# A change to a kernel

A Trainium2 kernel in raw Bass. Each change is traced through the code before it is run; then its result is given, and at the end why.

## The inputs

From the reference program:

~~~python
D_MODEL = 1024
BATCH = 1
SEQ = 128
DEPTH = 2
DEC_BATCH = 1
DEC_SEQ = 512
PAST_LEN = 128
GRID_W = 64
N_BRANCH = 4
BRANCH_W = 256
CONV_W = 3
GQA_HEADS = 4
GQA_KV_HEADS = 2
GQA_GROUP = GQA_HEADS // GQA_KV_HEADS
GQA_HEAD_DIM = 64
RET_HEADS = 4
RET_KEY_DIM = 64
RET_VAL_DIM = 64
RET_CHUNK = 128
DIFF_HEADS = 4
DIFF_HEAD_DIM = 32
Q_BLOCK = 128
ROPE_THETA = 10000.0
EPS = 1e-6
GQA_Q_W = GQA_HEADS * GQA_HEAD_DIM
GQA_KV_W = GQA_KV_HEADS * GQA_HEAD_DIM
RET_QK_W = RET_HEADS * RET_KEY_DIM
RET_V_W = RET_HEADS * RET_VAL_DIM
DIFF_QK_W = DIFF_HEADS * 2 * DIFF_HEAD_DIM
DIFF_V_W = DIFF_HEADS * 2 * DIFF_HEAD_DIM
IN_WIDTHS = (
    BRANCH_W, BRANCH_W, BRANCH_W, BRANCH_W,
    GQA_Q_W, GQA_KV_W, GQA_KV_W, BRANCH_W,
    RET_QK_W, RET_QK_W, RET_V_W, BRANCH_W,
    DIFF_QK_W, DIFF_QK_W, DIFF_V_W, BRANCH_W,
)
IN_W = sum(IN_WIDTHS)
kernel_name = "hybrid_prefix_diffusion_step"
~~~

The reference program's inputs, by name, type and shape:

~~~text
x_prompt: float32 [1, 128, 1024]
x_sample: float32 [1, 512, 1024]
cache_gqa_k: float32 [1, 2, 128, 2, 64]
cache_gqa_v: float32 [1, 2, 128, 2, 64]
cache_diff_k: float32 [1, 2, 128, 4, 2, 32]
cache_diff_v: float32 [1, 2, 128, 4, 64]
state_ret: float32 [1, 2, 2, 4, 64, 64]
c: float32 [1, 1024]
c_ctx: float32 [1024]
w_ada: float32 [2, 1024, 3072]
b_ada: float32 [2, 3072]
norm_gain: float32 [2, 1024]
w_in: float32 [2, 1024, 3840]
conv_w: float32 [2, 3, 256]
gqa_q_gain: float32 [2, 64]
gqa_k_gain: float32 [2, 64]
ret_decay: float32 [2, 2, 4]
diff_lambda: float32 [2, 4, 32]
diff_norm_gain: float32 [2, 64]
w_branch: float32 [2, 4, 256, 1024]
w_mgate: float32 [2, 1024, 4096]
w_out: float32 [2, 1024, 1024]
final_gain: float32 [1024]
~~~

## The kernel

This version passes the check below. Parts that the changes do not touch are left out, as marked.

~~~python
import math
from contextlib import ExitStack
import concourse.bass as bass
import concourse.mybir as mybir
from concourse.alu_op_type import AluOpType as ALU
ACT = mybir.ActivationFunctionType
AX = mybir.AxisListType
F32 = mybir.dt.float32
F32R = mybir.dt.float32r
P = 128
DM = 1024
KT = DM // P
DEPTH = 2
NT = 5
TOK = NT * P
HALF = TOK // 2
GRID_W = 64
RAW = 2
EARLY = 6
EARLY_SLOTS = [2, 3, 4, 5, 1]
CW = 256
WK = KT + 2
EPS = 1e-6
KEYS = 5 * P
CTX_KEYS = 5
O_SCALE = 2.0 ** -30
LAMBDA_INIT = [0.8 - 0.6 * math.exp(-0.3 * l) for l in range(DEPTH)]
A_BG, A_CG, A_IN, A_GATE = 0, 256, 512, 768
B_Q, B_KV, B_GATE = 1024, 1280, 1536
C_Q, C_K, C_V, C_GATE = 1792, 2048, 2304, 2560
D_Q, D_K, D_V, D_GATE = 2816, 3072, 3328, 3584
R_GAIN, R_BADA, R_CONV, R_CTX, R_C, R_END = 0, 16, 64, 76, 84, 92
C_ID, C_ONE, C_RF, C_GF, C_RB, C_GB, C_POS, C_HALF, C_END = 0, 128, 256, 384, 512, 640, 768, 772, 780
ROPE_B, ROPE_D = 4 * 2 * 64, 4 * 2 * 32
class Step:
    def __init__(self, kind, l=0, br="", t=0, h=0, n=0, kt=0, what="", part=0, comps=(), src="", col=0, branch=None,
                 c=0, blk=0, half=0, j=0, pi=0, dest="", b=0, k=0, q=0, of=None):
        self.of = of
        self.kind, self.l, self.br, self.t, self.h, self.n, self.kt = kind, l, br, t, h, n, kt
        self.what, self.part, self.comps, self.src, self.col, self.branch = what, part, comps, src, col, branch
        self.c, self.blk, self.half, self.j, self.pi, self.dest, self.b, self.k, self.q = c, blk, half, j, pi, dest, b, k, q
def spread(main, side):
    out, at = [], 0
    for i, m in enumerate(main):
        out += m
        upto = (i + 1) * len(side) // len(main)
        for s in side[at:upto]:
            out += s
        at = upto
    return out
def staged(rows):
    n = max(g for g, _, _ in rows) + 1
    out = [[] for _ in range(n)]
    for g, _, steps in sorted(rows, key=lambda r: (r[0], r[1])):
        out[g] += steps
    return out
def key_groups(l, br):
    rows = []
    for i, kt in enumerate([0, CTX_KEYS, 1, 2, 3, 4]):
        rows.append((i, 5, [Step("cat", l=l, br=br, what="k", kt=kt)]))
        rows.append((i + 1, 0, [Step("turn", l=l, br=br, what="k", kt=kt)]))
    return staged(rows)
# ... lines 63 to 114 left out
def make_plan():
    plan = []
    n_chunk = [0]
    def chunk(l, src, col, branch=None):
        c = Step("load", l=l, n=n_chunk[0], src=src, col=col, branch=branch)
        n_chunk[0] += 1
        return c
    def pieces(c):
        return [Step("split", l=c.l, n=c.n, part=i, of=c) for i in range(4 if c.branch is None else 5)]
    order = [0, 4, 1, 5, 2, 6, 3, 7]
    early = [Step("asplit", l=0, c=c, q=1) for c in order]
    later = [(l, g, kh) for l, g in ((0, 4), (0, 5), (1, 0), (1, 1), (1, 2), (1, 3), (1, 4), (1, 5)) for kh in range(2)]
    for l in range(DEPTH):
        phases = []
        def ysplits(br):
            return [Step("ysplit", l=l, br=br, half=h) for h in range(2)]
        def tok(src, col, dest):
            c = chunk(l, src, col)
            return c, [[Step("ztok", l=l, n=c.n, t=t, dest=dest)] for t in range(NT)]
# ... lines 134 to 148 left out
        def feat(col, dest):
            c = chunk(l, "w_in", col)
            return c, [[Step("zfeat", l=l, n=c.n, blk=b, half=h, dest=dest)] for b in range(2) for h in range(2)]
        def gates(i, pi, q):
            c = chunk(l, "w_mgate", i * DM + q * CW, branch=i)
            return c, [[Step("gate", l=l, n=c.n, blk=b, half=h),
                        Step("branch", l=l, n=c.n, blk=b, half=h, j=2 * q + b, pi=pi)]
                       for b in range(2) for h in range(2)]
        p1 = wide("w_in", (D_K, "dk"), (D_Q, "dq"), 0) if l else [tok("w_in", D_K, "dk"), tok("w_in", D_Q, "dq")]
# ... lines 158 to 167 left out
        def units(ch):
            out = []
            for c, us in ch:
                for k, u in enumerate(us):
                    out += [[("chunk", c, 2, 1)] * (k == 0) + [Step("pass", l=l, n=c.n, q=0, of=u[0])], [Step("pass", l=l, n=c.n, q=1, of=u[0])], u]
            return out
        def pair(two):
            (ck, _), (cq, _) = two
            k, q = units(two[:1]), units(two[1:])
            k[0][0], q[0] = ("chunk", ck, 1, 1), q[0][1:]
            q[9] = [("chunk", cq, 1, 1)] + q[9]
            kt, qt = ([sum(x[3 * t:3 * t + 3], []) for t in range(NT)] for x in (k, q))
            out = [kt[0]]
            for t in range(NT - 1):
                out += [kt[t + 1], qt[t]]
            return out + [qt[NT - 1]]
        body = []
        flat = lambda groups: [s for g in groups for s in g]
        if l == 0:
            def quarter(j):
                return [Step("adat", l=0, c=order[2 * j + 1]), Step("scales", l=0, part=j), Step("hquarter", l=0, part=j)]
            for i, c in enumerate(order):
                body += [p1[0][0]] * (i == 6) + [early[i]]
                body += [Step("hstat", l=0, t=i - 1)] * (i in (1, 2)) + [Step("xscale", l=0, t=i - 2)] * (i in (2, 3))
                body += [Step("hturn", l=0, t=0)] * (i == 3)
                if i % 2:
                    body += [Step("adat", l=0, c=order[i - 1])]
                elif i:
                    body += quarter(i // 2 - 1)
                if i == 7:
                    first = pieces(p1[0][0])
                    for piece in first:
                        piece.k = 1
                    body += first + [Step("lowpart", of=first[p]) for p in (0, 1)]
                body += [Step("hearly", l=0, t=1)] * (i == 4)
                body += [Step("ada", l=0, c=c, of=early[i])]
            body += [Step("xfirst", l=0, t=t) for t in (2, 3, 4)] + [*quarter(3), Step("lowpart", of=first[2]), Step("lowpart", of=first[3]), Step("hturn", l=0, t=1), Step("hstat", l=0, t=2), Step("xscale", l=0, t=2)]
        if l == 0:
            for i, unit in enumerate(pair(p1)):
                body += unit
                if i in (1, 3, 5):
                    t = 2 + i // 2
                    body += [Step("hturn", l=l, t=t)] + [Step("hstat", l=l, t=t + 1), Step("xscale", l=l, t=t + 1)] * (t + 1 < NT)
        else:
            for i in range(NT + 1):
                body += flat(p1[3 * i:3 * i + 3])
                if i < 3:
                    body += [Step("xscale", l=l, t=4)] * (i == 1) + [Step("hturn", l=l, t=2 + i)]
        body += [Step("decays")] * (l == 0)
        u = units(pa)
# ... lines 218 to 237 left out
        for i, t, part in ((0, NT - 2, 1), (1, NT - 1, 0), (5, NT - 1, 1)):
# ... lines 239 to 303 left out
def number(plan):
# ... lines 305 to 307 left out
    raw_total = [0] * EARLY
    chunk_used, first_piece = {}, {}
    pieces_of, es_turn, head_to, qslot_sc, last_big = {}, {}, {}, {}, {}
    raws, comb_of, v_tiles, z_tiles = {}, {}, {}, {}
    for s in plan:
        k = s.kind
        s.before = dict(n)
        if k in ("load", "asplit"):
            s.slot = EARLY_SLOTS[n["asplit"] % 5] if s.q == 1 else n["raw"] % RAW
            s.last = raws.get(s.slot)
            raws[s.slot] = s
            raw_total[s.slot] += 32 if k == "load" and s.branch is not None else 16
            s.raw_target = raw_total[s.slot]
            n["raw"] += s.q != 1
            if k == "asplit":
                s.a = n["asplit"]
                n["asplit"] += 1
        if k == "split":
            s.rows = (2 * s.part, 2 * s.part + 2)
            s.used = chunk_used.get(s.n - 2)
            n["pieces"] += 1
# ... lines 329 to 380 left out
        if k == "branch":
            s.tg = n["tg"] - 1
            if s.pi == 0:
                n["mod"] = n["tg"]
        if k in ("turn", "pt", "hturn", "rturn") and not (k == "turn" and s.br == "B" and s.what == "q"):
            s.tp = n["tp"]
            s.tp_h = n["hturn"]
            n["tp"] += 1
        if k == "hturn":
            n["hturn"] += 1
        if k in ("pv", "oturn", "yturn", "delta", "rout", "adat") or (k == "turn" and s.br == "B" and s.what == "q"):
            s.to = n["to"]
            n["to"] += 1
        if k in ("map", "rscore"):
            s.sc = n["sc"]
            s.sc_exp, s.sc_sm = n["exps"], n["rscore"]
            n["sc"] += 1
            if k == "map":
                s.map = n["maps"]
# ... lines 400 to 483 left out
        if s.kind in ("hstat", "ystat"):
# ... lines 485 to 488 left out
def build(nc, t_in, t_out, x_mid, gate_rows):
    plan = make_plan()
    ctx = ExitStack()
    with ctx:
        def sb(name, shape, dt=F32):
            return ctx.enter_context(nc.sbuf_tensor(name, shape, dt))
        def bank(name, cols=512):
            return ctx.enter_context(nc.psum_tensor(name, [P, cols], F32))
        def sem(name):
            return ctx.enter_context(nc.semaphore(name))
# ... lines 499 to 520 left out
        cst = sb("cst", [P, 256])
# ... lines 522 to 546 left out
        ident, ones = cst[:, 0:P], cst[:, P:2 * P]
        E, PT, CAT = 0, 4 * TOK, 6 * TOK
        catb = work[:, CAT:CAT + 1024]
        x_res = [za[:, 0:2, :].rearrange("p a b -> p (a b)"), za[:, 2:4, :].rearrange("p a b -> p (a b)"),
                 zv[:, 0:4, :].rearrange("p a b -> p (a b)"), work[:, E:E + 1024],
                 work[:, E + 1024:E + 2048]]
# ... lines 553 to 555 left out
        x_scaled = lambda l, t: mflat[:, (t % 2) * DM:(t % 2 + 1) * DM] if l else x_res[t]
        def raw_slot(i):
            return w_raw[:, i, 0:KT, :] if i < RAW else early_raw[:, i - RAW, :, :] if i < 5 else mflat[:, 0:KT * CW].rearrange("p (k n) -> p k n", k=KT)
        def ada_half(s):
            return raw_slot(s.slot).rearrange("p (a b) n -> p a (b n)", b=2)
        def raw_rows(s):
            a, b = s.rows
            return raw_slot(s.of.slot)[:, a:b, :] if b <= KT else w_raw[:, s.of.slot, a:b, :]
# ... lines 564 to 578 left out
        G = [bank("G0"), bank("G1")]
        BK = bank("BK")
        S = bank("S", 1024)
        TP = bank("TP", 1024)
        TO = bank("TO")
        raw_in = [sem(f"raw_in{i}") for i in range(EARLY)]
        small_in = sem("small_in")
        tables_in, cols_ready, tanh_done, cond_ready = sem("tables_in"), sem("cols_ready"), sem("tanh_done"), sem("cond_ready")
        ada_used, ada_added = sem("ada_used"), sem("ada_added")
# ... lines 588 to 590 left out
        x_in, xr_in = [sem(f"x_in{t}") for t in range(NT)], sem("xr_in")
        state_in, gain_in = sem("state_in"), sem("gain_in")
        hi_done, lo_done = sem("hi_done"), sem("lo_done")
        big_done, big_evac, out_evac = sem("big_done"), sem("big_evac"), sem("out_evac")
        bk_done, bk_evac, tg_used = sem("bk_done"), sem("bk_evac"), sem("tg_used")
        tp_done, tp_evac, h_half = sem("tp_done"), sem("tp_evac"), sem("h_half")
# ... lines 597 to 601 left out
        hh_done, hl_done = sem("hh_done"), sem("hl_done")
        hq_act, hq_dve, hq_hi = sem("hq_act"), sem("hq_dve"), sem("hq_hi")
        y_ready, yh_done, yl_done = sem("y_ready"), sem("yh_done"), sem("yl_done")
        mh_done, ml_done = sem("mh_done"), sem("ml_done")
        onorm_done = sem("onorm_done")
        kdec_done, qdec_done, scan_done = sem("kdec_done"), sem("qdec_done"), sem("scan_done")
        gate_out, gate_in = sem("gate_out"), sem("gate_in")
        x_added, x_new, stored, cache_out = sem("x_added"), sem("x_new"), [sem(f"stored{t}") for t in range(NT)], sem("cache_out")
        y_stored = sem("y_stored")
        dve_step, act_step = sem("dve_step"), sem("act_step")
        setup_act, setup_dve, setup_pe, mod_done = sem("setup_act"), sem("setup_dve"), sem("setup_pe"), sem("mod_done")
        vec_done = sem("vec_done")
        x_tile = lambda l, t: (x_mid[t * P:(t + 1) * P, :] if l else
                               t_in["x_prompt"][0] if t == 0 else t_in["x_sample"][0, (t - 1) * P:t * P, :])
        y_tile = lambda t: t_out["y_prompt"][0] if t == 0 else t_out["y_sample"][0, (t - 1) * P:t * P, :]
        x_mid_tile = lambda t: x_mid[t * P:(t + 1) * P, :]
        vec_index = {}
        for s in plan:
            if s.kind == "vec" and s.part == 1 and (s.br, s.t) != ("D", 0):
                vec_index[(s.l, s.br, s.t)] = len(vec_index) + 1
        on_index, yt_index = {}, {}
        for s in plan:
            if s.kind == "onorm" and s.part == 1:
                on_index[(s.l, s.br, s.t)] = len(on_index) + 1
            if s.kind == "yturn":
                yt_index[(s.l, s.br, s.t)] = len(yt_index) + 1
        def raw_chunk(s):
            w = t_in["w_ada" if s.kind == "asplit" else s.src][s.l]
            col = s.c * CW if s.kind == "asplit" else s.col
            return w[:, col:col + CW].rearrange("(k p) c -> p k c", p=P)
        block = ctx.enter_context(nc.Block())
        @block.sync
        def _(sp):
            sp.dma_start(table[R_CTX:R_C, :], t_in["c_ctx"].rearrange("(r c) -> r c", c=P)).then_inc(tables_in, 16)
            sp.dma_start(table[R_C:R_END, :], t_in["c"].rearrange("b (r c) -> (b r) c", c=P)).then_inc(tables_in, 16)
            sp.dma_start(cst[:, :], t_in["consts"][:, 0:256]).then_inc(tables_in, 16)
            sp.dma_start(table[R_GAIN:R_BADA, :], t_in["norm_gain"].rearrange("l (r c) -> (l r) c", c=P)).then_inc(tables_in, 16)
            sp.dma_start(table[R_BADA:R_CONV, :], t_in["b_ada"].rearrange("l (r c) -> (l r) c", c=P)).then_inc(tables_in, 16)
            sp.dma_start(table[R_CONV:R_CTX, :], t_in["conv_w"].rearrange("l k (r c) -> (l k r) c", c=P)).then_inc(tables_in, 16)
            sp.dma_start(small[:, :], t_in["consts"][:, C_HALF:C_END]).then_inc(small_in, 16)
            for s in plan:
                if s.kind in ("load", "asplit"):
                    if s.last and s.last.kind == "load":
                        sp.wait_ge(lo_done, s.last.last_piece)
                    elif s.last and s.last.q == 1:
                        sp.wait_ge(ada_used, s.last.a + 1)
                    elif s.last:
                        sp.wait_ge(ada_added, s.last.last_use)
                    if s.kind == "asplit" and s.q == 0:
                        sp.dma_start(ada_half(s), t_in["w_ada"][s.l][4 * P * s.half:4 * P * (s.half + 1), 512 * s.c:512 * s.c + 512]
                                     .rearrange("(k p) c -> p k c", p=P)).then_inc(raw_in[s.slot], 16)
                        continue
                    sp.dma_start(raw_slot(s.slot), raw_chunk(s)).then_inc(raw_in[s.slot], 16)
                    if s.kind == "load" and s.branch is not None:
                        q = (s.col % DM)
                        sp.dma_start(w_raw[:, s.slot, KT:WK, :],
                                     t_in["w_branch"][s.l, s.branch][:, q:q + CW].rearrange("(k p) c -> p k c", p=P)
                                     ).then_inc(raw_in[s.slot], 16)
                    if s.kind == "load" and s.n == 1:
                        sp.dma_start(shape_c, t_in["consts"][:, C_RF:C_HALF]).then_inc(consts_in, 16)
                        sp.dma_start(lg[:, :, :, :].rearrange("p l a h -> p (l a h)"),
                                      t_in["ret_decay"].rearrange("l a h -> (l a h)").partition_broadcast(P)).then_inc(params_in, 16)
                        sp.dma_start(rb[:, 0:256], t_in["diff_lambda"].rearrange("l a d -> (l a d)").partition_broadcast(P)).then_inc(params_in, 16)
                        sp.dma_start(qk_gain[:, :, 0, :], t_in["gqa_q_gain"].partition_broadcast(P)).then_inc(params_in, 16)
                        sp.dma_start(qk_gain[:, :, 1, :], t_in["gqa_k_gain"].partition_broadcast(P)).then_inc(params_in, 16)
                        sp.dma_start(d_gain[:, :, :], t_in["diff_norm_gain"].partition_broadcast(P)).then_inc(params_in, 16)
                        sp.dma_start(rope_b[:, :, :, :], t_in["rope_b"].rearrange("p (t a n) -> p t a n", t=4, a=2)).then_inc(consts_in, 16)
                        sp.dma_start(rope_d[:, :, :, :], t_in["rope_d"].rearrange("p (t a n) -> p t a n", t=4, a=2)).then_inc(consts_in, 16)
                if s.kind == "ynorm":
                    sp.wait_ge(x_new, 2 * s.t + s.part + 1)
                    half = slice(512 * s.part, 512 * s.part + 512)
                    sp.dma_start(y_tile(s.t)[:, half], x_res[s.t][:, half]).then_inc(y_stored, 16)
            sp.wait_ge(y_stored, 32 * NT)
        @block.gpsimd
        def _(pool):
            for t in range(2):
                pool.dma_start(x_res[t], x_tile(0, t)).then_inc(x_in[t], 16)
            pool.wait_ge(small_in, 16)
            for s in plan:
                if s.kind == "xfirst":
                    pool.wait_ge(ada_used, s.before["ada"])
                    pool.dma_start(x_res[s.t], x_tile(0, s.t)).then_inc(x_in[s.t], 16)
                if s.kind == "hstat":
                    if s.t == (0 if s.l else 2):
                        if s.l > 0:
                            pool.wait_ge(to_done, s.before["to"])
                        pool.dma_start(kc[:, :], t_in["cache_diff_k"][0, s.l].rearrange("t h c d -> t (h c d)")).then_inc(cache_in, 16)
                        pool.dma_start(zv[:, NT, :], t_in["cache_diff_v"][0, s.l].rearrange("t h d -> t (h d)")).then_inc(cache_in, 16)
                if s.kind == "ztok" and s.t == 0:
                    if s.dest in ("dk", "dv"):
                        pool.wait_ge(big_evac, s.before["big_act"] + 1)
# ... lines 693 to 703 left out
                    if s.dest == "ck":
                        pool.wait_ge(tp_done, s.before["tp"])
                        pool.wait_ge(to_done, s.before["to"])
                        for d, (c, p0) in enumerate([(0, 0), (3, 64)]):
# ... lines 708 to 725 left out
                if s.kind == "gate_out":
                    pool.wait_ge(to_evac, s.before["to"])
                    pool.wait_ge(as_evac, s.before["adas"])
                    pool.wait_ge(tp_evac, s.before["tp"])
                    pool.wait_ge(cache_out, 16 * 6 * (s.l + 1))
                    for c in range(2):
                        pool.dma_start(gate_rows[s.l, c].rearrange("(k p) -> p k", p=P), mod[:, s.l, 2 * KT:3 * KT, c],
                                       allow_slow_non_contiguous=True).then_inc(gate_out, 16)
                if s.kind == "xload":
                    pool.wait_ge(big_done, s.before["big"])
                    if s.l > 0:
                        pool.wait_ge(stored[s.t], 16 * s.l)
                    pool.dma_start(x_res[s.t], x_tile(s.l, s.t)).then_inc(xr_in, 16)
                if s.kind == "gate_in":
                    pool.wait_ge(big_done, s.before["big"])
                    pool.wait_ge(gate_out, 32 * (s.l + 1))
                    pool.dma_start(gate_bc[:, s.c, :], gate_rows[s.l, s.c].partition_broadcast(P)).then_inc(gate_in, 16)
# ... lines 743 to 749 left out
                if s.kind == "xout":
                    pool.wait_ge(x_added, s.before["out"])
                    pool.dma_start(x_mid_tile(s.t), x_res[s.t]).then_inc(stored[s.t], 16)
            for t in range(NT):
                pool.wait_ge(stored[t], 16 * (DEPTH - 1))
# ... lines 755 to 770 left out
        def cat_source(s):
            if s.what == "k":
                return kc[:, :] if s.kt == 0 else za[:, 0 if s.kt == CTX_KEYS else s.kt, 256:512]
            return za[:, s.t, 128 * s.part:128 * s.part + 128] if s.br == "D" else za[:, s.t, 0:256]
        def cat_tile(s):
            return s.t if s.what == "q" else 0 if s.kt == CTX_KEYS else s.kt
        def e_slot(i):
            return work[:, E + i * TOK:E + (i + 1) * TOK]
        def p_slot(m):
            at = (PT, PT + TOK, E + 2 * TOK, E + 3 * TOK)[m.p_slot] + m.p_at
            return work[:, at:at + (P if m.t == 0 else TOK)]
        def y_source(br):
            return merged[:, 2:4, :] if br == "A" else gy[:, :, :]
        A_SLOT = {"bg": 0, "cg": 2, "in": 4, "agate": 6}
        @block.scalar
        def _(act):
            steps = [0]
            def after(ins):
                steps[0] += 1
                ins.then_inc(act_step, 1)
                act.wait_ge(act_step, steps[0])
            act.wait_ge(cols_ready, 1)
            nc.scalar.activation(tanh_c, cols[:, R_CTX:R_END], ACT.Tanh, scale=0.5).then_inc(tanh_done, 1)
            for s in plan:
# ... lines 795 to 805 left out
                            nc.scalar.activation(dq[:, s.l, :, d], lg[:, s.l, d, :], ACT.Exp, scale=pos[:, d:d + 1])
                            nc.scalar.activation(dk[:, s.l, :, d], lg[:, s.l, d, :], ACT.Exp, scale=pos[:, 2 + d:3 + d])
                            nc.scalar.activation(cd[64 * d:64 * d + 64, s.l, :], lg[64 * d:64 * d + 64, s.l, d, :], ACT.Exp, scale=float(P))
                    if i >= 2:
                        act.wait_ge(mask_done, i - 1)
                    for d in range(2):
                        nc.scalar.activation(decay[:, P * (2 * (i % 2) + d):P * (2 * (i % 2) + d + 1)],
                                             rel[:, 2 * d, :], ACT.Exp, scale=lg[:, s.l, d, s.h:s.h + 1]).then_inc(mask_exp, 1)
                if k == "split":
                    act.wait_ge(raw_in[s.of.slot], s.of.raw_target)
                    if s.n >= 2:
                        for done, count in zip((big_done, bk_done), s.used):
                            if count:
                                act.wait_ge(done, count)
                    a, b = s.rows
                    nc.scalar.activation(w_hi[:, s.n % 2, a:b, :], raw_rows(s), ACT.Copy).then_inc(hi_done, 1)
                elif k == "hstat":
                    if s.l == 0:
                        act.wait_ge(x_in[s.t], 16)
                        if s.t:
                            act.wait_ge(sq_done, s.t)
                        nc.scalar.activation(squares, x_res[s.t], ACT.Square, accum_out=ssum[:, s.t:s.t + 1]).then_inc(sq_done, 1)
                elif k == "square":
                    act.wait_ge(x_added, s.of.before["out"] + 1)
                    act.wait_ge(yl_done, s.before["ysplit"])
                    act.wait_ge(sq_done, NT + s.before["square"])
# ... lines 832 to 834 left out
                elif k == "hquarter":
# ... lines 836 to 838 left out
                    nc.scalar.activation(hf[0][:, 2 * j * P:(2 * j + 1) * P], TP[:, j * P:(j + 1) * P], ACT.Identity,
                                         scale=gs[:, 2 * j, 0:1], bias=mod[:, 0, 2 * j, 0:1]).then_inc(tp_evac if j == 3 else hq_act, 1)
                    if j == 3:
                        act.wait_ge(tp_evac, 1)
                        act.wait_ge(h_half, 1)
                    else:
# ... lines 845 to 848 left out
                elif k == "hturn" and (s.l, s.t) != (0, 0):
                    act.wait_ge(mod_done, s.l + 4)
                    act.wait_ge(tp_done, s.tp + 1)
                    done = s.l * NT + s.t
                    if done >= 2:
                        act.wait_ge(hl_done, done - 1)
                    if s.l > 0:
                        act.wait_ge(ml_done, NT * s.l)
                    c = 0 if s.t == 0 else 1
                    turned = S if (s.l, s.t) == (0, 1) else TP
                    for kt in range(4):
                        ins = nc.scalar.activation(hf[s.t % 2][:, kt * P:(kt + 1) * P], turned[:, kt * P:(kt + 1) * P], ACT.Identity,
                                                   scale=gs[:, kt, c:c + 1], bias=mod[:, s.l, kt, c:c + 1])
                    ins.then_inc(tp_evac, 1)
                    act.wait_ge(tp_evac, s.tp + 1)
                    act.wait_ge(h_half, done + 1)
                    if s.big0:
                        act.wait_ge(big_done, s.big0)
                    nc.scalar.activation(h_hi[:, :, s.t * P:(s.t + 1) * P], hf[s.t % 2].rearrange("p (k n) -> p k n", k=KT),
                                         ACT.Copy).then_inc(hh_done, 1)
                elif k in ("ztok", "zfeat", "gate"):
                    g = G[s.bank]
                    if k == "ztok" and s.first:
                        if s.dest in ("bkv", "ck"):
                            act.wait_ge(to_done, s.before["to"])
                            act.wait_ge(cat_lo, s.before["cat"])
                            act.wait_ge(cache_out, 16 * (6 * s.l + (2 if s.dest == "bkv" else 4)))
                    if k == "ztok" and s.dest in ("dk", "dq", "dv"):
                        if s.l > 0:
                            act.wait_ge(stored[2 if s.dest == "dv" else min(s.t // 2, 1)], 16 * s.l)
# ... lines 879 to 882 left out
                    if k == "gate" or s.dest in ("gate", "agate"):
                        if s.tg >= 2:
                            act.wait_ge(tg_used, s.tg - 1)
                    act.wait_ge(big_done, s.big + 1)
                    if k == "ztok":
                        t = s.t
# ... lines 889 to 926 left out
                elif k == "turn":
                    act.wait_ge(tp_done, s.tp + 1)
                    if s.what == "k":
                        act.wait_ge(sc_done, s.before["sc"])
                        m = 8 if s.br == "D" else 4
                        nc.scalar.activation(k_stack[:, 0:m, s.kt * P:(s.kt + 1) * P], TP[:, 0:m * P].rearrange("p (m n) -> p m n", m=m),
                                             ACT.Copy).then_inc(tp_evac, 1)
                    else:
                        act.wait_ge(sc_done, s.q_free)
                        nc.scalar.activation(q_stack[:, s.qs % 2, :, :], TP[:, 0:512].rearrange("p (m n) -> p m n", m=4),
                                             ACT.Copy).then_inc(tp_evac, 1)
                elif k == "map":
                    if s.l > 0 and (s.br, s.t, s.h) == ("D", 0, 0):
# ... lines 940 to 954 left out
                elif k == "pt":
                    n = P if s.t == 0 else TOK
                    act.wait_ge(tp_done, s.tp + 1)
                    if s.pt_free:
                        act.wait_ge(to_done, s.pt_free)
                    nc.scalar.activation(p_slot(s), TP[:, 0:n], ACT.Copy).then_inc(tp_evac, 1)
                elif k == "rturn":
                    act.wait_ge(to_done, s.before["to"])
                    act.wait_ge(tp_done, s.tp + 1)
                    nc.scalar.activation(rt, TP[:, :].rearrange("p (k n) -> p k n", k=8), ACT.Copy).then_inc(tp_evac, 1)
                elif k == "ysplit":
                    if s.br == "A":
# ... lines 967 to 972 left out
                elif k == "msplit":
                    act.wait_ge(tg_used, s.before["tg"])
                    act.wait_ge(big_done, s.before["big"])
                    t = slice(s.t * P, (s.t + 1) * P)
                    nc.scalar.activation(h_hi[:, :, t], merged[:, :, t], ACT.Copy).then_inc(mh_done, 1)
        @block.vector
        def _(dve):
            steps = [0]
            def after(*ins):
                for i in ins:
                    i.then_inc(dve_step, 1)
                steps[0] += len(ins)
                dve.wait_ge(dve_step, steps[0])
            V = nc.vector
            def ask_rstd(s, src, m, width, scratch, eps=EPS):
                after(V.tensor_tensor(scratch, src, src, ALU.mult))
                dve.wait_ge(pow_done, s.pow - 1)
                after(V.tensor_reduce(msq[:, 0:m], scratch, AX.X, ALU.add))
                V.tensor_scalar(st[:, 0:m], msq[:, 0:m], 1.0 / width, eps, ALU.mult, ALU.add).then_inc(pow_ask, 1)
# ... lines 992 to 998 left out
            after(V.scalar_tensor_tensor(out=both, in0=tanh_c.rearrange("p (c k) -> p c k", c=2), scalar=1.0,
                                         in1=cols[:, R_CTX:R_END].rearrange("p (c k) -> p c k", c=2), op0=ALU.add, op1=ALU.mult))
            V.tensor_scalar(cond, cond, 0.5, None, ALU.mult).then_inc(cond_ready, 1)
            lgf = lg[:, :, :, :].rearrange("p l a h -> p (l a h)")
            lam = rb[:, 0:256].rearrange("p (l a b d) -> p l a b d", l=DEPTH, a=2, b=2)
            for s in plan:
# ... lines 1005 to 1028 left out
                if k == "lowpart":
                    s = s.of
                    a, b = s.rows
                    dve.wait_ge(hi_done, s.piece)
                    V.tensor_tensor(w_lo[:, s.n % 2, a:b, :], raw_rows(s), w_hi[:, s.n % 2, a:b, :].bitcast(F32), ALU.subtract).then_inc(lo_done, 1)
                if k == "ada":
                    dve.wait_ge(ada_used, s.a + 1)
                    dve.wait_ge(to_done, s.before["to"])
                    V.tensor_copy(ada_rows[:, :], BK[:, 0:CW]).then_inc(bk_evac, 1)
                elif k == "adat":
                    dve.wait_ge(to_done, s.to + 1)
# ... lines 1040 to 1043 left out
                elif k == "adav":
                    dve.wait_ge(raw_in[s.of.slot], s.of.raw_target)
                    if s.half == 0 and s.part == 0:
                        dve.wait_ge(as_done, s.before["adas"])
# ... lines 1048 to 1051 left out
                    for c in range(2):
                        w = cond[:, 4 * s.half + s.part, c:c + 1]
                        if s.half == 0 and s.part == 0:
                            V.tensor_scalar(ada_sum[:, c, :], row, w, None, ALU.mult).then_inc(ada_added, 1)
                        else:
                            V.scalar_tensor_tensor(out=ada_sum[:, c, :], in0=row, scalar=w, in1=ada_sum[:, c, :],
# ... lines 1058 to 1081 left out
                elif k == "xscale":
# ... lines 1083 to 1085 left out
                    if s.l > 0:
                        dve.wait_ge(ml_done, NT * s.l)
                        dve.wait_ge(mh_done, NT * s.l)
                    V.tensor_scalar(x_scaled(s.l, s.t), x_res[s.t], rs[:, s.t:s.t + 1], None, ALU.mult).then_inc(xs_done, 1)
                elif k == "hquarter":
                    j = s.part
# ... lines 1092 to 1104 left out
                elif k == "hturn" and (s.l, s.t) != (0, 0):
                    dve.wait_ge(tp_done, s.tp + 1)
                    dve.wait_ge(mod_done, s.l + 4)
                    done = s.l * NT + s.t
                    if done >= 2:
                        dve.wait_ge(hh_done, done - 1)
                        dve.wait_ge(hl_done, done - 1)
                    c = 0 if s.t == 0 else 1
                    turned = S if (s.l, s.t) == (0, 1) else TP
                    for kt in range(4, KT):
                        ins = V.tensor_scalar(hf[s.t % 2][:, kt * P:(kt + 1) * P], turned[:, kt * P:(kt + 1) * P], gs[:, kt, c:c + 1],
                                              mod[:, s.l, kt, c:c + 1], ALU.mult, ALU.add)
                    ins.then_inc(h_half, 1)
                    dve.wait_ge(hh_done, done + 1)
                    V.tensor_tensor(h_lo[:, :, s.t * P:(s.t + 1) * P], hf[s.t % 2].rearrange("p (k n) -> p k n", k=KT),
                                    h_hi[:, :, s.t * P:(s.t + 1) * P].bitcast(F32), ALU.subtract).then_inc(hl_done, 1)
                elif k == "zfeat" and s.dest in ("gate", "agate"):
                    half = slice(s.half * HALF, (s.half + 1) * HALF)
                    dst = gy[:, s.blk, half] if s.dest == "gate" else merged[:, A_SLOT[s.dest] + s.blk, half]
                    dve.wait_ge(big_evac, s.before["big_act"] + 1)
                    V.scalar_tensor_tensor(out=dst, in0=tg[:, s.tg % 2, :], scalar=1.0, in1=dst, op0=ALU.add,
                                           op1=ALU.mult).then_inc(tg_used, 1)
                elif k == "branch":
                    half = slice(s.half * HALF, (s.half + 1) * HALF)
                    dve.wait_ge(bk_done, s.bk + 1)
                    dve.wait_ge(big_evac, s.before["big_act"])
# ... lines 1131 to 1200 left out
                elif k == "map":
                    dve.wait_ge(sc_done, s.sc + 1)
                    col, n = s.es % 8, len(s.comps)
                    if s.t == 0:
                        V.tensor_reduce(neg_max[:, col:col + n], S[:, :].rearrange("p (a n) -> p a n", a=2)[:, 0:n, 0:P], AX.X, ALU.max,
                                        negate=True).then_inc(max_ready, 1)
                    else:
                        V.tensor_reduce(neg_max[:, col:col + 1], S[:, :].rearrange("p (a n) -> p a n", a=2)[:, :, 0:HALF], AX.XY, ALU.max,
                                        negate=True).then_inc(max_ready, 1)
                elif k == "comb":
                    col, n = s.es % 8, P if s.t == 0 else TOK
                    inv = e_inv[:, s.t % 2, s.h, :]
                    dve.wait_ge(exp_done, s.exps)
                    if s.br == "B":
                        after(V.reciprocal(inv[:, 0:1], e_sum[:, col:col + 1]))
                        V.tensor_scalar(e_slot(s.e_at[0])[:, 0:n], e_slot(s.e_at[0])[:, 0:n], inv[:, 0:1], None, ALU.mult).then_inc(comb_done, 1)
                        continue
                    r = ratio[:, s.h:s.h + 1]
# ... lines 1219 to 1270 left out
                elif k == "delta":
                    dve.wait_ge(tp_done, s.before["tp"])
                    dve.wait_ge(to_done, s.to + 1)
                    src = TO[:, 0:256].rearrange("p (h n) -> p h n", h=4)
# ... lines 1275 to 1294 left out
                elif k == "qdecay":
                    dve.wait_ge(tp_done, s.before["tp"])
                    x = za[:, s.t, 0:256].rearrange("p (h d) -> p h d", h=4).unsqueeze(2).broadcast_to([P, 4, 2, 64])
                    V.tensor_tensor(catb[:, 0:512].rearrange("p (h a d) -> p h a d", h=4, a=2), x,
# ... lines 1299 to 1312 left out
                elif k == "out":
                    dve.wait_ge(big_done, s.big + 1)
                    dve.wait_ge(xr_in, 16 * NT * (s.l + 1))
                    dve.wait_ge(gate_in, 32 * (s.l + 1))
# ... lines 1317 to 1322 left out
                    dve.wait_ge(out_evac, s.before["out"] + 1)
                    V.tensor_tensor(x_res[s.t][:, half], x_res[s.t][:, half], tmp, ALU.add).then_inc(x_added, 1)
                elif k == "ystat":
                    dve.wait_ge(pow_done, s.pow - 1)
# ... lines 1327 to 1336 left out
        def _(pe):
            mm = nc.tensor.matmul
            def tp_free(s):
                if s.tp:
                    pe.wait_ge(tp_evac, s.tp)
                if s.tp_h:
                    pe.wait_ge(h_half, s.tp_h)
            pe.wait_ge(tables_in, 16 * 6)
            nc.tensor.transpose(TP[:, 0:R_END], table[0:R_END, :], ident[0:R_END, 0:R_END]).then_inc(setup_pe, 1)
            pe.wait_ge(cond_ready, 1)
            for s in plan:
                k = s.kind
                if k in ("pass", "ztok", "zfeat", "gate", "out"):
# ... lines 1350 to 1359 left out
                    else:
                        pe.wait_ge(hl_done, NT * (s.l + 1))
                    pe.wait_ge(hi_done, s.pieces if s.piece0 is None or i else s.piece0 + 1)
                    w = s.n % 2
                    token = s.kind in ("ztok", "out")
# ... lines 1365 to 1373 left out
                    if i == 2:
                        pe.wait_ge(lo_done, s.pieces if s.piece0 is None else s.piece0 + 1)
                    for kt in range(KT):
                        first, last = i == 0 and kt == 0, i == 2 and kt == KT - 1
# ... lines 1378 to 1385 left out
                    if i == 2:
                        ins.then_inc(big_done, 1)
                if k == "branch":
                    if s.bk_evac:
# ... lines 1390 to 1392 left out
                    pe.wait_ge(yl_done, s.before["ysplit"] - 1 + s.half)
                    pe.wait_ge(lo_done, s.pieces)
                    half = slice(s.half * HALF, (s.half + 1) * HALF)
                    c = slice(s.blk * P, (s.blk + 1) * P)
                    w = s.n % 2
                    for i, (a, b) in enumerate([(w_hi, y_hi), (w_hi, y_lo), (w_lo, y_hi)]):
                        for kt in range(2):
                            ins = mm(BK[:, 0:HALF], a[:, w, KT + kt, c], b[:, kt, half], start=i == 0 and kt == 0, stop=i == 2 and kt == 1)
                    ins.then_inc(bk_done, 1)
                if k == "ada":
                    if s.bk_evac:
                        pe.wait_ge(bk_evac, s.bk_evac)
                    if s.bk_tg:
                        pe.wait_ge(tg_used, s.bk_tg)
                    pe.wait_ge(raw_in[s.of.slot], s.of.raw_target)
                    raw = raw_slot(s.of.slot)
                    for kt in range(KT):
                        r = 32 * (kt % 4)
                        ins = mm(BK[r:r + 32, 0:CW], cond_w[:, 2 * kt:2 * kt + 32], raw[:, kt, :], start=kt < 4, stop=kt >= 4, tile_position=(0, r))
                    ins.then_inc(ada_used, 1)
                elif k == "adat":
                    if s.to:
# ... lines 1415 to 1454 left out
                elif k == "map":
# ... lines 1456 to 1459 left out
                    if s.before["adas"]:
                        pe.wait_ge(as_evac, s.before["adas"])
                    pe.wait_ge(to_evac if s.br == "B" else tp_evac, s.q_need)
                    if s.br == "B" and s.t == 0 and s.h == 0:
                        pe.wait_ge(tp_evac, s.k_need)
                    for i, comp in enumerate(s.comps):
                        if s.t == 0:
# ... lines 1467 to 1482 left out
                elif k == "pv":
                    if s.to:
                        pe.wait_ge(to_evac, s.to)
                    pe.wait_ge(tp_evac, s.tp_need)
                    pe.wait_ge(big_evac, s.v_need)
                    if s.t > 0:
# ... lines 1489 to 1523 left out
                elif k == "rscore":
# ... lines 1525 to 1528 left out
                    if s.before["adas"]:
                        pe.wait_ge(as_evac, s.before["adas"])
                    pe.wait_ge(tp_evac, s.before["tp"])
                    for h in range(4):
                        r = slice(64 * (h % 2), 64 * (h % 2) + 64)
# ... lines 1534 to 1550 left out
INS = ["x_prompt", "x_sample", "cache_gqa_k", "cache_gqa_v", "cache_diff_k", "cache_diff_v", "state_ret", "c", "c_ctx",
       "w_ada", "b_ada", "norm_gain", "w_in", "conv_w", "gqa_q_gain", "gqa_k_gain", "ret_decay", "diff_lambda",
       "diff_norm_gain", "w_branch", "w_mgate", "w_out", "final_gain"]
OUTS = [("y_prompt", (1, P, DM)), ("y_sample", (1, 4 * P, DM)), ("gqa_k", (1, DEPTH, P, 2, 64)), ("gqa_v", (1, DEPTH, P, 2, 64)),
# ... lines 1555 to 1575 left out
def kernel(**inputs):
# ... lines 1577 to 1582 left out
    t_in = {n: nc.dram_tensor("in_" + n, a.shape, F32, kind="ExternalInput").ap() for n, a in arrays.items()}
    t_out = {n: nc.dram_tensor("out_" + n, shape, F32, kind="ExternalOutput").ap() for n, shape in OUTS}
    x_mid = nc.dram_tensor("x_mid", (NT * P, DM), F32, kind="Internal").ap()
    gate_rows = nc.dram_tensor("gate_rows", (DEPTH, 2, DM), F32, kind="Internal").ap()
# ... lines 1587 to 1590 left out
~~~

## The check

Each version is built for the chip and then run in the instruction-level simulator with its race detector on. The run must end, and the outputs must be finite and agree with the reference within bounds. A version can fail by a data race, a semaphore race, a deadlock, NaN or inf, wrong values, a read of memory that it has not written, or a refusal by the build. The simulator fills memory that was never written with NaN and refuses most reads of bytes that still belong to an earlier tile.

## Change 1, to the kernel above

~~~diff
--- before.py
+++ after.py
@@ -19,6 +19,7 @@
 EARLY = 6
 EARLY_SLOTS = [2, 3, 4, 5, 1]
 CW = 256
+WARM_ADA, WARM_TURN = 1, 2
 WK = KT + 2
 EPS = 1e-6
 KEYS = 5 * P
@@ -185,23 +186,22 @@
         flat = lambda groups: [s for g in groups for s in g]
         if l == 0:
             def quarter(j):
-                return [Step("adat", l=0, c=order[2 * j + 1]), Step("scales", l=0, part=j), Step("hquarter", l=0, part=j)]
+                return [Step("adat", l=0, c=order[2 * j + 1]), Step("warm", part=WARM_TURN), Step("scales", l=0, part=j), Step("hquarter", l=0, part=j)]
             for i, c in enumerate(order):
-                body += [p1[0][0]] * (i == 6) + [early[i]]
+                body += [early[i]]
                 body += [Step("hstat", l=0, t=i - 1)] * (i in (1, 2)) + [Step("xscale", l=0, t=i - 2)] * (i in (2, 3))
                 body += [Step("hturn", l=0, t=0)] * (i == 3)
                 if i % 2:
                     body += [Step("adat", l=0, c=order[i - 1])]
                 elif i:
                     body += quarter(i // 2 - 1)
-                if i == 7:
-                    first = pieces(p1[0][0])
-                    for piece in first:
-                        piece.k = 1
-                    body += first + [Step("lowpart", of=first[p]) for p in (0, 1)]
                 body += [Step("hearly", l=0, t=1)] * (i == 4)
-                body += [Step("ada", l=0, c=c, of=early[i])]
-            body += [Step("xfirst", l=0, t=t) for t in (2, 3, 4)] + [*quarter(3), Step("lowpart", of=first[2]), Step("lowpart", of=first[3]), Step("hturn", l=0, t=1), Step("hstat", l=0, t=2), Step("xscale", l=0, t=2)]
+                body += [Step("ada", l=0, c=c, of=early[i])] + [Step("warm", part=WARM_ADA)] * (i > 1)
+            first = pieces(p1[0][0])
+            for piece in first:
+                piece.k = 1
+            body += [p1[0][0]] + [Step("xfirst", l=0, t=t) for t in (2, 3, 4)] + first[:2] + quarter(3) + first[2:]
+            body += [Step("lowpart", of=piece) for piece in first] + [Step("hturn", l=0, t=1), Step("hstat", l=0, t=2), Step("xscale", l=0, t=2)]
         if l == 0:
             for i, unit in enumerate(pair(p1)):
                 body += unit
@@ -316,7 +316,7 @@
             s.slot = EARLY_SLOTS[n["asplit"] % 5] if s.q == 1 else n["raw"] % RAW
             s.last = raws.get(s.slot)
             raws[s.slot] = s
-            raw_total[s.slot] += 32 if k == "load" and s.branch is not None else 16
+            raw_total[s.slot] += 64 if k == "load" and s.n == 0 else 32 if k == "load" and s.branch is not None else 16
             s.raw_target = raw_total[s.slot]
             n["raw"] += s.q != 1
             if k == "asplit":
@@ -651,6 +651,10 @@
                         sp.dma_start(ada_half(s), t_in["w_ada"][s.l][4 * P * s.half:4 * P * (s.half + 1), 512 * s.c:512 * s.c + 512]
                                      .rearrange("(k p) c -> p k c", p=P)).then_inc(raw_in[s.slot], 16)
                         continue
+                    if s.kind == "load" and s.n == 0:
+                        for i in range(4):
+                            sp.dma_start(raw_slot(s.slot)[:, 2 * i:2 * i + 2, :], raw_chunk(s)[:, 2 * i:2 * i + 2, :]).then_inc(raw_in[s.slot], 16)
+                        continue
                     sp.dma_start(raw_slot(s.slot), raw_chunk(s)).then_inc(raw_in[s.slot], 16)
                     if s.kind == "load" and s.branch is not None:
                         q = (s.col % DM)
@@ -812,7 +816,7 @@
                         nc.scalar.activation(decay[:, P * (2 * (i % 2) + d):P * (2 * (i % 2) + d + 1)],
                                              rel[:, 2 * d, :], ACT.Exp, scale=lg[:, s.l, d, s.h:s.h + 1]).then_inc(mask_exp, 1)
                 if k == "split":
-                    act.wait_ge(raw_in[s.of.slot], s.of.raw_target)
+                    act.wait_ge(raw_in[s.of.slot], s.of.raw_target if s.n else 16 * (s.part + 1))
                     if s.n >= 2:
                         for done, count in zip((big_done, bk_done), s.used):
                             if count:
@@ -1399,6 +1403,9 @@
                         for kt in range(2):
                             ins = mm(BK[:, 0:HALF], a[:, w, KT + kt, c], b[:, kt, half], start=i == 0 and kt == 0, stop=i == 2 and kt == 1)
                     ins.then_inc(bk_done, 1)
+                if k == "warm":
+                    for _ in range(s.part):
+                        mm(G[1][:, 0:CW], ident, cst[:, :], start=True, stop=True)
                 if k == "ada":
                     if s.bk_evac:
                         pe.wait_ge(bk_evac, s.bk_evac)
~~~

### Trace

1. The diff, hunk by hunk.
 - Constants `WARM_ADA, WARM_TURN = 1, 2`.
 - Plan for layer 0: `quarter(j)` gains a `warm` step with part 2. The load of chunk 0 moves from before `early[6]` to after all eight early steps. The pieces of chunk 0 move from i == 7 to around `quarter(3)`, and all four lowparts come after them. A `warm` step with part 1 follows each `ada` with i > 1.
 - `number`: `raw_total` grows by 64 for chunk 0.
 - Sync queue: chunk 0 is fetched by four DMAs of two k-rows each, all incrementing `raw_in[s.slot]`.
 - Scalar `split`: for chunk 0 the wait becomes `16 * (s.part + 1)`.
 - Tensor queue: `warm` runs matmuls into `G[1][:, 0:CW]` from `ident` and `cst`.

2. Plan order. `early[0..7]` use slots 2, 3, 4, 5, 1, 2, 3, 4. Chunk 0 takes `n["raw"] % RAW` = 0, since asplits with q == 1 add nothing to `n["raw"]`. Slot 0 has no earlier user, so `s.last` is None, and moving the load does not change its slot. Chunk 1 takes slot 1, whose last user is the asplit with a = 4. The sync queue then waits for `ada_used` at 5. Nothing there is disturbed.

3. Can the moved load starve somebody? On the sync queue it now follows asplit 7, which waits `ada_used` >= 3. The PE increments that from `ada` steps that need `raw_in` of their own slots and the `bk_evac` copies on Vector. No visible wait of those involves chunk 0. Scalar reaches `first[:2]` after the earlier quarters, so its new wait on `raw_in[0]` depends only on the sync queue. The printed lines close no cycle.

4. Lowparts. Removed from the i == 7 position are two Vector waits `dve.wait_ge(hi_done, s.piece)`. They reappear after `quarter(3)`. Scalar issues splits 0 and 1, then hquarter 3, then splits 2 and 3. In hquarter 3, Scalar waits for `tp_evac` 1 and `h_half` 1. Vector reaches its own hquarter 3 before any lowpart, so it does not hold Scalar back through `hi_done`. Both queues progress. The numbering of `s.piece` lies in left-out lines, but the pieces stay in the order 0, 1, 2, 3.

5. `xfirst`: the Pool wait is `ada_used >= s.before["ada"]`. All eight `ada` steps still precede it, so the value is 8 as before, and the early weight slots have been consumed before `x_res[2..4]` is loaded.

6. `warm` operands. `ident` is `cst[:, 0:P]` and the moving operand is `cst` [128, 256], both float32 in SBUF. The output is 256 fp32 columns, 1 KiB, inside one 2 KiB bank. The PE has already passed `pe.wait_ge(tables_in, 16 * 6)`. Six DMAs go to that semaphore and 96 is their total, so `cst` is written. The operands are legal and initialised.

7. Could `G[1]` be read by another engine while `warm` writes it? The last `warm` is in `quarter(3)`, before the first `pass` unit from `pair(p1)`. Scalar reads `G[s.bank]` only after `big_done >= s.big + 1`, which counts real chunk products issued later on the PE. The Trainium skill states that matmuls start and complete in program order, and each group's first product has start set. The printed setup steps use TP, TO, BK and S, not G. Some PE lines for these steps are left out. On what is shown the bank is idle.

8. `warm` has no semaphore, so no count shifts. Its kind matches none of the printed branches in `number`, and `Step` supplies its defaults. The following `ada` still waits on `bk_evac`. Its BK output is a different bank.

9. The total for chunk 0. Before, it was one DMA of +16. Now it is four of +16 = 64, and `raw_total[0]` grows by 64. `s.n == 0` with kind load is met once, because `n_chunk` runs across both layers, and `k == "load"` excludes the asplits whose default n is 0. The next slot 0 user, chunk 2, gets target 80 or 96, and its issue waits for `lo_done` of chunk 0's last piece. The totals agree.

10. The intermediate values. The sync queue issues, with no wait between:
 i = 0: rows 0:2, +16 on `raw_in[0]`
 i = 1: rows 2:4, +16
 i = 2: rows 4:6, +16
 i = 3: rows 6:8, +16.
 Scalar waits: part 0 at 16 then reads rows 0:2; part 1 at 32 then reads rows 2:4; part 2 at 48 then reads rows 4:6; part 3 at 64. Does 16 mean that DMA 0 landed? Each DMA has 128 partitions outermost and spreads over k = 16 engines, each posting its own +1. Sixteen increments can be, say, 10 from DMA 0 and 6 from DMA 1. The Trainium skill's DMA page says exactly this of two in-flight DMAs sharing a semaphore: the wait can pass before the earlier one has fully landed, and stale partitions were observed. Same queue and same issuer do not repair it, since completion is not FIFO per issuing engine.

11. Is there any other ordering before Scalar's read? The `split` branch has only the `raw_in` wait for n = 0, since `s.n >= 2` is false. Then `activation(w_hi[...], raw_rows(s), ACT.Copy)` reads immediately. The sync queue has no wait before DMA 1, 2 or 3. Thus waits at 16, 32 and 48 can be met by different sets of increments; only 64 is sound. The branch load of other chunks also issues two DMAs on one semaphore, but every split of it waits for the full `raw_target`, and `x_in` and `stored` are separate per tile. The pattern of step 10 is new in this change.

12. How it would show. Four unordered DMA increments are outstanding on `raw_in[0]` and a wait asks for a partial sum. That ambiguity exists in the program on every schedule, whichever DMA actually lands first. The associated data hazard, reading rows 0:2 of slot 0 while DMA 0 is unfinished, stems from the same wait. The semaphore ambiguity is the more direct description.

13. Weighing. The moved load, the reordered pieces and the warm matmuls close on the printed lines. The partial waits do not. The forecast is a semaphore race on `raw_in[0]`, at the first Scalar split of chunk 0, ahead of a data race on the raw rows as second candidate. A pass would need the detector to treat DMAs of one queue as completing in order.

Verdict before the run: it fails with a semaphore race (chance of passing: 14 in 100).

### Result

The version failed with a semaphore race.

~~~text
SemaphoreRace: Activation (I-547) waits for semaphore $100 raw_in0 >= 16, which can be met by SP (I-72) (incremented it to 16) and also by SP (I-75) (incremented it to 64): on hardware the wait may pass after either.
~~~

## Trying a fix

Step 10 found it: Activation's wait for raw_in0 >= 16 can be met by the SP increments to 16 (I-72) or 64 (I-75), from the four unordered DMAs. Each partial wait needs its own semaphore; waiting for 64 everywhere would abandon piecewise arrival.

~~~diff
--- before.py
+++ after.py
@@ -317,5 +317,5 @@
             s.last = raws.get(s.slot)
             raws[s.slot] = s
-            raw_total[s.slot] += 64 if k == "load" and s.n == 0 else 32 if k == "load" and s.branch is not None else 16
+            raw_total[s.slot] += 32 if k == "load" and s.branch is not None else 16
             s.raw_target = raw_total[s.slot]
             n["raw"] += s.q != 1
@@ -583,4 +583,5 @@
         TO = bank("TO")
         raw_in = [sem(f"raw_in{i}") for i in range(EARLY)]
+        chunk0_in = [sem(f"chunk0_in{i}") for i in range(3)] + [raw_in[0]]
         small_in = sem("small_in")
         tables_in, cols_ready, tanh_done, cond_ready = sem("tables_in"), sem("cols_ready"), sem("tanh_done"), sem("cond_ready")
@@ -654,5 +655,5 @@
                     if s.kind == "load" and s.n == 0:
                         for i in range(4):
-                            sp.dma_start(raw_slot(s.slot)[:, 2 * i:2 * i + 2, :], raw_chunk(s)[:, 2 * i:2 * i + 2, :]).then_inc(raw_in[s.slot], 16)
+                            sp.dma_start(raw_slot(s.slot)[:, 2 * i:2 * i + 2, :], raw_chunk(s)[:, 2 * i:2 * i + 2, :]).then_inc(chunk0_in[i], 16)
                         continue
                     sp.dma_start(raw_slot(s.slot), raw_chunk(s)).then_inc(raw_in[s.slot], 16)
@@ -817,5 +818,5 @@
                                              rel[:, 2 * d, :], ACT.Exp, scale=lg[:, s.l, d, s.h:s.h + 1]).then_inc(mask_exp, 1)
                 if k == "split":
-                    act.wait_ge(raw_in[s.of.slot], s.of.raw_target if s.n else 16 * (s.part + 1))
+                    act.wait_ge(raw_in[s.of.slot] if s.n else chunk0_in[s.part], s.of.raw_target if s.n else 16)
                     if s.n >= 2:
                         for done, count in zip((big_done, bk_done), s.used):
~~~

Each quarter of chunk 0 now has one DMA and one wait for 16 on its own semaphore. The last uses raw_in[0], whose total returns to 16; chunk 2 adds to it only after lo_done covers all four pieces. Three more semaphores must fit. A left-out wait on chunk 0, or a conflict over G[1] under the warm matmuls, could still surface, but the printed lines favour a pass. Chance of passing: 86 in 100.

The patched version passed the check.

The run confirms that the printed lines no longer race; the warm matmuls and the new order passed only together, and the version was not run on a chip. The patch cures the fault, keeps the four overlapping DMAs and costs three semaphores. "Each partial wait needs its own semaphore" is too strong: waits on the sync queue between the DMAs would also do, without the overlap. That `lo_done` "covers all four pieces" rests on `last_piece`, set in left-out lines. No other printed place needs mending.

## Why change 1 failed

The deciding rule comes from the message and agrees with the Trainium skill's DMA page: completion is not FIFO per issuing engine, so a partial count on a semaphore shared by DMAs in flight together names no particular DMA. Before the change, one DMA carried the whole chunk and `raw_target` was the full total. A chip could be harmed too: the skill reports stale partitions in this pattern on trn2, and the split could then copy stale rows into `w_hi` (this kernel on a chip: not run).

The trace in hindsight. The forecast was right, for the right cause. Steps 10 and 11 decided it, and both hold. Step 4 rested on unprinted `s.piece` numbering, and step 7 on partly unprinted PE lines for the idle `G[1]`. The patched version keeps the warm matmuls and the lowpart order, and its pass agrees with both steps without testing either alone. The data hazard named second in step 13 is not in the patched version, since each split waits for its own DMA.

To carry over. When one DMA is split into several so that consumers can start early, check whether any wait asks for less than the semaphore's outstanding total. If it does, and the pieces are to stay in flight together, each piece, or each group of pieces that is always waited for in full together, needs its own semaphore, even when one queue issues them all.
